# A change to a kernel

A Trainium2 kernel in raw Bass. Each change is traced through the code before it is run; then its result is given, and at the end why.

## The inputs

From the reference program:

~~~python
D_MODEL = 1024
BATCH = 1
SEQ = 256
DEPTH = 2
DEC_BATCH = 8
DEC_SEQ = 4
PAST_LEN = 2048
PAGE_SIZE = 128
D_MIX = D_MODEL
D_A = D_MIX // 4
D_B = D_MIX // 4
D_C = D_MIX // 4
D_D = D_MIX - D_A - D_B - D_C
CONV_A_W = 31
CONV_C_W = 3
CHUNK = 128
N_HEADS_B = 4
HD_B = D_B // N_HEADS_B
POOL_WINDOWS = (2, 4, 8, 16)
N_POOL_GROUPS = 4
POOL_GC = D_D // N_POOL_GROUPS
POOL_PAST = 15
D_IN = 2 * D_A + 2 * D_B + 3 * D_C + D_D
SPLIT_POINTS = (D_A, 2 * D_A, 2 * D_A + D_B, 2 * D_A + 2 * D_B, 2 * D_A + 2 * D_B + D_C,
                2 * D_A + 2 * D_B + 2 * D_C, 2 * D_A + 2 * D_B + 3 * D_C)
D_FF = (7 * D_MODEL) // 2
N_EXPERTS = 8
TOP_K = 2
MOE_BLOCK = 128
N_DENSE = (DEPTH + 1) // 2
N_MOE = DEPTH // 2
ALPHA = (2.0 * DEPTH) ** 0.25
BETA = (8.0 * DEPTH) ** -0.25
LN_EPS = 1e-5
kernel_name = "hymba_conv_gmlp_pool_deepnorm_decode"
~~~

The reference program's inputs, by name, type and shape:

~~~text
x_prompt: float32 [1, 256, 1024]
x_sample: float32 [8, 4, 1024]
state_conv_a: float32 [2, 8, 30, 256]
state_conv_c: float32 [2, 8, 2, 256]
state_pool_d: float32 [2, 8, 15, 256]
ln_in_g: float32 [1024]
ln_in_b: float32 [1024]
w_in: float32 [2, 1024, 2048]
conv_a_w: float32 [2, 31, 256]
conv_a_b: float32 [2, 256]
ln_a_g: float32 [2, 256]
ln_a_b: float32 [2, 256]
ln_v_g: float32 [2, 256]
ln_v_b: float32 [2, 256]
w_s: float32 [2, 4, 128, 128]
b_s: float32 [2, 4, 128]
conv_c_w: float32 [2, 3, 256]
w_pool: float32 [2, 4, 64, 64]
pool_scale: float32 [2, 256]
w_out: float32 [2, 1024, 1024]
ln_mix_g: float32 [2, 1024]
ln_mix_b: float32 [2, 1024]
w_ff_gate: float32 [1, 1024, 3584]
w_ff_up: float32 [1, 1024, 3584]
w_ff_down: float32 [1, 3584, 1024]
w_router: float32 [1, 1024, 8]
w_e_gate: float32 [1, 8, 1024, 3584]
w_e_up: float32 [1, 8, 1024, 3584]
w_e_down: float32 [1, 8, 3584, 1024]
ln_ffn_g: float32 [2, 1024]
ln_ffn_b: float32 [2, 1024]
~~~

## The kernel

This version passes the check below. Parts that the changes do not touch are left out, as marked.

~~~python
from contextlib import ExitStack
import numpy as np
import concourse.bass as bass
from concourse import mybir
ALU = mybir.AluOpType
ACT = mybir.ActivationFunctionType
AX_X = mybir.AxisListType.X
F32 = mybir.dt.float32
F32R = mybir.dt.float32r
I32 = mybir.dt.int32
P = 128
DEPTH, D_MODEL, SEQ, DEC_BATCH, DEC_SEQ = 2, 1024, 256, 8, 4
# ... lines 13 to 23 left out
TT = 3
TC = TOKENS + 2
XW = 304
TILE_ROWS = [P, P, TOKENS - 2 * P]
SLOTS = 6
SPLIT = 3
FPC = 2
# ... lines 31 to 60 left out
LN_AT = {n: sum(LN_BLOCKS[m] for m in LNS[:i]) for i, n in enumerate(LNS)}
def vec_at(name, layer=None):
    if layer is None:
        return {"ln_in_g": 0, "ln_in_b": KB}[name]
    at = 2 * KB + layer * VEC_LAYER
# ... lines 66 to 71 left out
    at = 0
# ... lines 73 to 77 left out
def build(nc, t_in, t_out):
    ctx = ExitStack()
    with ctx:
# ... lines 81 to 124 left out
        bank = [ctx.enter_context(nc.psum_tensor(f"bank{i}", [P, 512], F32)) for i in range(8)]
# ... lines 126 to 133 left out
        at = 0
        acc_a_w, at = part(work, at, MB, TC)
        sig_w, at = part(work, at, MB, TC)
        gv_w, at = part(work, at, MB, TC)
        gu_w, at = part(work, at, MB, TC)
        cc_w, at = part(work, at, MB, TC)
        acc_a, sig, gv, gu, cc = (v[:, :, 0:TOKENS] for v in (acc_a_w, sig_w, gv_w, gu_w, cc_w))
        vn, at = part(work, at, MB, TOKENS)
        sq_s, at = part(work, at, MB, TOKENS)
        acc_c, at = part(work, at, MB, LEN_C)
        sum_a, at = part(work, at, MB, LEN_D)
        sum_b, at = part(work, at, MB, LEN_D)
        v_tok, at = part(work, at, TT, MB * P)
# ... lines 147 to 167 left out
        at = 0
        gate_e, at = part(work, at, 2, GC)
# ... lines 170 to 176 left out
        h_tok_hi = over_work("h_tok_hi", [P, TT, D_MODEL])
        h_tok_lo = over_work("h_tok_lo", [P, TT, D_MODEL])
        sel = over_work("sel", [P, TT, 2 * W])
        at = 0
# ... lines 181 to 184 left out
        y_hi = [nc.alloc_sbuf_tensor_at(f"y_hi{e}", [P, KB, W], F32R, offset=o) for e, o in enumerate((ext_at, h_at))]
        y_lo = [nc.alloc_sbuf_tensor_at(f"y_lo{e}", [P, KB, W], F32R, offset=o + 4 * KB * W)
                for e, o in enumerate((ext_at, h_at))]
# ... lines 188 to 196 left out
        slot_gate, at = part(ybuf, at, 2)
        item_pos, at = part(ybuf, at, TT, N_ITEMS)
        item_gate, at = part(ybuf, at, TT, N_ITEMS)
        logit, at = part(ybuf, at, TT, N_EXPERTS)
        logit_t, at = part(ybuf, at, TOKENS)
        key, at = part(ybuf, at, TT, N_EXPERTS)
        hot1, at = part(ybuf, at, TT, N_EXPERTS)
        hot2, at = part(ybuf, at, TT, N_EXPERTS)
        chosen, at = part(ybuf, at, TT, N_EXPERTS)
        cand_pos, at = part(ybuf, at, TT, CAND)
        cand_gate, at = part(ybuf, at, TT, CAND)
        col, at = part(ybuf, at, 8, TT)
        counts, at = part(ybuf, at, N_EXPERTS)
        is_extra, at = part(ybuf, at, CAND)
        extra_rank, at = part(ybuf, at, CAND)
        picked, at = part(ybuf, at, MAX_EXTRA, CAND)
        tmp, at = part(ybuf, at, max(MAX_EXTRA, CAND) * CAND)
        tab_f, at = part(ybuf, at, 1 + MAX_EXTRA)
# ... lines 215 to 220 left out
        before = const("before")
# ... lines 222 to 246 left out
        h_turned, h_tok_hi_done, h_tok_lo_done = sem("h_turned"), sem("h_tok_hi_done"), sem("h_tok_lo_done")
# ... lines 248 to 273 left out
        for layer in range(DEPTH):
            for j, c in enumerate(Z_CHUNKS):
                stream.append((t_in["w_in"][layer, 0, c], z_ready, 16 * layer + FPC * (j + 1)))
            for j, c in enumerate(OUT_CHUNKS):
# ... lines 278 to 302 left out
        item_place = {c: p for p, c in enumerate(item_chunks)}
# ... lines 304 to 322 left out
        TURNS = [(0, 0), (1, 0), (0, 1), (1, 1), (2, 0), (2, 1)]
        block = ctx.enter_context(nc.Block())
        @block.sync
        def _(sp):
# ... lines 327 to 330 left out
            for c, (src, _, _) in enumerate(stream):
# ... lines 332 to 341 left out
            def load_item(i, expert):
                for p, (kind, g, half) in enumerate(item_chunks):
# ... lines 344 to 368 left out
        def _(pe):
            mm = nc.tensor.matmul
            def ln_sums(name, x, sq, ready):
# ... lines 372 to 394 left out
                for t in range(TT):
                    rows = TILE_ROWS[t]
# ... lines 397 to 400 left out
            def w_parts(out, c, at, hi, lo, first, last):
                slot = cut_no(c) % SPLIT
                w1, w2 = w_hi[slot][:, at:at + P], w_lo[slot][:, at:at + P]
                for n, (w, x) in enumerate(((w1, hi), (w1, lo), (w2, hi))):
                    ins = mm(out, w, x, start=(first and n == 0), stop=(last and n == 2), skip_group_check=True)
                return ins
            def z_first(layer, c0, norm):
                if layer == 0:
                    slot = cut_no(c0) % SPLIT
                    pe.wait_ge(bias_lo, 1)
                    for turn, (w, x) in enumerate(((w_hi, x_hi), (w_lo, x_hi), (w_hi, x_lo))):
# ... lines 412 to 456 left out
            def mixer(layer, c0, norm):
# ... lines 458 to 526 left out
                for n, d in enumerate(EARLY):
# ... lines 528 to 531 left out
                for n, d in enumerate(EARLY):
# ... lines 533 to 547 left out
            def dense(c0, norm):
                first = [(which, f) for which in range(2) for f in range(FPC)]
                pe.wait_ge(lo_done, cut_no(c0) + 2)
                pe.wait_ge(bias_lo, DEFERRED.index("mix0") + 1)
                for k in range(KB):
# ... lines 553 to 557 left out
                    for which, f in first:
# ... lines 559 to 561 left out
                            last.then_inc(up_ready if which else gate_ready, 1)
                for g in range(1, GROUPS):
                    for which, ready in ((0, gate_ready), (1, up_ready)):
                        c = c0 + 2 * g + which
                        pe.wait_ge(lo_done, cut_no(c) + 1)
                        for f in range(FPC * g, FPC * (g + 1)):
                            if f >= 3 and which == 0:
                                pe.wait_ge(act_done, f - 2)
                            for k in range(KB):
                                last = w_parts(bank[2 * (f % 3) + which][:, 0:TC], c,
                                               k * FPC * P + f % FPC * P, x_hi[:, k, 0:TC], x_lo[:, k, 0:TC],
                                               k == 0, k == KB - 1)
                            last.then_inc(ready, 1)
                c0 += 2 * GROUPS
                def down(f, d):
                    at = f % 2 * TOKENS
                    return w_parts(bank[(6 + d) % 8][:, 0:TOKENS], c0 + f // FPC, f % FPC * D_MODEL + d * P,
                                   ad_hi[:, at:at + TOKENS], ad_lo[:, at:at + TOKENS], f == 0, f == FB - 1)
                for f in range(FB - FPC):
                    if f % FPC == 0:
                        pe.wait_ge(lo_done, cut_no(c0 + f // FPC) + 1)
                    pe.wait_ge(act_lo_done, f + 1)
                    for d in (0, 1, 4, 5, 6, 7, 2, 3) if f == 0 else range(KB):
                        if f == 0 and d in (4, 6, 2):
                            pe.wait_ge(act_done, FB - {4: 2, 6: 1, 2: 0}[d])
                        last = down(f, d)
                    last.then_inc(down_chunk, 1)
                pe.wait_ge(lo_done, cut_no(c0 + GROUPS - 1) + 1)
                pe.wait_ge(act_lo_done, FB)
                for d in range(KB):
                    for f in range(FB - FPC, FB):
                        last = down(f, d)
                    last.then_inc(proj_ready, 1)
                return c0 + GROUPS
            pe.wait_ge(ones_ready, 1)
            norm = ln_sums("in", h, sq_l, lambda b: pe.wait_ge(x_in[b // 4], 16))
            next(norm)
            c, norm = mixer(0, 0, norm)
            c = dense(c, norm)
            norm = ln_sums("ffn0", r, sq_l, lambda b: pe.wait_ge(r_ready, KB + b + 1))
            next(norm)
            c, norm = mixer(1, c, norm)
            def raw_logits(first, last):
                for k in range(first, last):
                    ins = mm(bank[0][0:N_EXPERTS, 0:TOKENS], router_g[:, k, :], r[:, k, :], start=(k == 0),
                             stop=(k == KB - 1))
                return ins
            pe.wait_ge(router_set, 4)
            mm(bank[1][:, 96:96 + N_EXPERTS], ones[:, :], router_bias[:, :], start=True, stop=True).then_inc(bias_logits, 1)
            next(norm)
            raw_logits(0, 4)
            next(norm)
            raw_logits(4, KB).then_inc(logits_ready, 1)
            def turn_tokens(t, k):
                rows = TILE_ROWS[t]
                return nc.tensor.transpose(bank[2 + 2 * t + k // 4][0:rows, k % 4 * P:(k % 4 + 1) * P],
                                           h[:, k, t * P:t * P + rows], ident)
            for k in range(KB):
                pe.wait_ge(ln_out, LN_AT["mix1"] + k + 1)
                if k == 4:
                    pe.wait_ge(logits_out, 1)
                    for t in range(TT):
                        rows = TILE_ROWS[t]
                        last = nc.tensor.transpose(bank[1][0:rows, 64 + t * 8:64 + t * 8 + 8],
                                                   logit_t[0:8, t * P:t * P + rows], ident[0:8, 0:8])
                    last.then_inc(logits_turned, 1)
                for t in range(2):
                    last = turn_tokens(t, k)
                    if k % 4 == 3:
                        last.then_inc(h_turned, 1)
            for half in range(2):
                for k in range(4 * half, 4 * half + 4):
                    last = turn_tokens(2, k)
                last.then_inc(h_turned, 1)
            pe.wait_ge(chosen_ready, 1)
            all_chosen = chosen.rearrange("p t e -> p (t e)")
            mm(bank[1][:, 0:24], before[:, :], all_chosen[:, 0:24], start=True, stop=False, skip_group_check=True)
            mm(bank[1][:, 8:24], ones[:, :], all_chosen[:, 0:16], start=False, stop=False, skip_group_check=True)
            mm(bank[1][:, 16:24], ones[:, :], all_chosen[:, 0:8], start=False, stop=True,
               skip_group_check=True).then_inc(pos_ready, 1)
# ... lines 642 to 652 stand in the diff
                last.then_inc(gathered, 1)
            def gather_one(n, half):
                pe.wait_ge(sel_ready, PAIRS + n - N_EXPERTS + 1)
                for k in range(4 * half, 4 * half + 4):
                    for t in range(TT):
                        for rows in (h_tok_hi, h_tok_lo):
                            last = mm(bank[2 + half][:, k % 4 * W:(k % 4 + 1) * W],
                                      rows[:, t, k * P:(k + 1) * P], sel[:, t, 0:W],
                                      start=(t == 0 and rows is h_tok_hi), stop=(t == TT - 1 and rows is h_tok_lo))
                last.then_inc(gathered, 1)
            def parts(out, hi, lo, w_at, columns, first, last):
                slot = (CUT0 + w_at) % SPLIT
                for n, (x, w) in enumerate(((hi, w_hi), (hi, w_lo), (lo, w_hi))):
                    ins = mm(out, x, w[slot][:, columns], start=(first and n == 0), stop=(last and n == 2),
# ... lines 667 to 677 stand in the diff
            def item(i, e, x_from, n_scat, after, x_next=None):
                def hidden(kind, g):
                    out = bank[2 * (g % 2) + (kind == "up")][:, 0:GC]
                    for half in range(2):
                        p = item_place[kind, g, half]
                        if kind == "gate" and g == 0:
                            pe.wait_ge(x_lo_done, x_from + (half + 1 if after == "one" else 2 * half + 2))
                        pe.wait_ge(lo_done, i * CPI + CUT0 + p + 1)
                        for k in range(KB // 2):
                            kk = half * (KB // 2) + k
                            last = parts(out, xs_hi[:, e, kk, :], xs_lo[:, e, kk, :], p, slice(k * GC, (k + 1) * GC),
                                         kk == 0, kk == KB - 1)
                        last.then_inc(chunk_done, 1)
                def turn(g):
                    pe.wait_ge(e_act, i * E_GROUPS + g + 1)
                    for f in range(GB):
                        last = nc.tensor.transpose(bank[6][:, f * W:(f + 1) * W], gate_e[:, g % 2, f * P:(f + 1) * P],
                                                   ident)
                    last.then_inc(a_turned, 1)
                def down(g, half):
                    p = item_place["down", g, half]
                    pe.wait_ge(a_lo_done, i * E_GROUPS + g + 1)
                    pe.wait_ge(lo_done, i * CPI + CUT0 + p + 1)
                    for f in range(GB // 2):
                        ff = half * (GB // 2) + f
                        for d in range(2):
                            at = f * D_MODEL + d * 512
                            last = parts(bank[4 + d][:, :], a_hi[g % 2][:, ff, :], a_lo[g % 2][:, ff, :], p,
                                         slice(at, at + 512), g == 0 and ff == 0,
                                         g == E_GROUPS - 1 and ff == GB - 1)
                    last.then_inc(chunk_done, 1)
                hidden("gate", 0)
                pe.wait_ge(sel_w_ready, i + 1)
                pe.wait_ge(added, (n_scat + 1) * KB)
                for t in range(TT):
                    rows = TILE_ROWS[t]
                    last = nc.tensor.transpose(bank[7][:, t * P:t * P + rows], sel_w[0:rows, t, :], ident[0:rows, 0:rows])
                last.then_inc(sel_turned, 1)
                hidden("up", 0)
                for g in range(1, E_GROUPS):
                    if g >= 2:
                        pe.wait_ge(e_act, i * E_GROUPS + g - 1)
                    hidden("gate", g)
                    turn(g - 1)
                    hidden("up", g)
                    down(g - 1, 0)
                    if g == E_GROUPS - 1:
                        turn(g)
                    down(g - 1, 1)
                if after == "pair":
                    gather_pair(x_next, 0)
                    gather_pair(x_next, 1)
                if after == "one":
                    gather_one(i + 1, 0)
                for half in range(2):
                    down(E_GROUPS - 1, half)
                if after == "pair":
                    for q in (2, 3):
                        pe.wait_ge(x_lo_done, 4 * x_next + q - 1)
                        gather_pair(x_next, q)
                if after == "one":
                    gather_one(i + 1, 1)
                if after == "hold":
                    return
                pe.wait_ge(scat_ready, i + 1)
                of = (0, 1) if after == "pair" else (e,)
                for d in range(KB):
                    if d % 4 == 0:
                        pe.wait_ge(y_lo_done, i * 2 + d // 4 + 1)
                    if d == 5 and after == "pair":
                        pe.wait_ge(x_lo_done, 4 * x_next + 3)
                    if d == 6 and after == "pair":
                        pe.wait_ge(x_lo_done, 4 * x_next + 4)
                    if d == 5 and after == "one":
                        pe.wait_ge(x_lo_done, 4 * PAIRS + 2 * (i + 1 - N_EXPERTS) + 1)
                    if d == 6 and after == "one":
                        pe.wait_ge(x_lo_done, 4 * PAIRS + 2 * (i + 1 - N_EXPERTS) + 2)
                    if d == 7:
                        pe.wait_ge(added, (n_scat + 1) * KB + 1)
                    out = bank[SCATTER_BANKS[d]][:, 0:TOKENS]
# ... lines 758 to 772 left out
        def _(act):
# ... lines 774 to 913 left out
            for n, (t, half) in enumerate(TURNS):
                rows = TILE_ROWS[t]
# ... lines 916 to 918 left out
                A(h_tok_hi[0:rows, t, half * 512:(half + 1) * 512], bank[2 + 2 * t + half][0:rows, :],
                  ACT.Copy).then_inc(h_tok_hi_done, 1)
            act.wait_ge(route, 5)
            A(col[:, 2, :], col[:, 2, :], ACT.Exp).then_inc(exp_done, 1)
# ... lines 923 to 934 left out
            def item(i, e, after, x_next=None, n_items=None):
# ... lines 936 to 960 left out
                if n_items is None:
# ... lines 962 to 987 left out
        def _(dve):
# ... lines 989 to 1000 left out
            def cut(c):
                n = cut_no(c)
                dve.wait_ge(hi_done, n + 1)
                V.tensor_tensor(w_lo[n % SPLIT][:, :], ring[c % SLOTS][:, :], w_hi[n % SPLIT][:, :].bitcast(F32),
                                ALU.subtract).then_inc(lo_done, 1)
            def bias_parts(bias):
                n = DEFERRED_BIAS.index(bias)
                dve.wait_ge(bias_hi, n + 1)
                V.tensor_tensor(x_lo[:, :, TOKENS:TOKENS + 1], vec[:, bias:bias + KB].unsqueeze(2),
                                x_hi[:, :, TOKENS:TOKENS + 1].bitcast(F32), ALU.subtract).then_inc(bias_lo, 1)
            def scaled_lo(name, x, g, b):
                dve.wait_ge(in_hi_done, in_cuts(name) + b + 1)
                V.scalar_tensor_tensor(out=x_lo[:, b, 0:TOKENS], in0=x[:, b, :], scalar=vec[:, g + b:g + b + 1],
                                       in1=x_hi[:, b, 0:TOKENS].bitcast(F32), op0=ALU.mult,
                                       op1=ALU.subtract).then_inc(in_lo_done, 1)
# ... lines 1016 to 1032 left out
            def ln_variance(name):
# ... lines 1034 to 1036 left out
                for t in range(TT):
                    rows = TILE_ROWS[t]
# ... lines 1039 to 1046 left out
            def residual(use, before, order=range(KB), summed=None):
                dve.wait_ge(ln_out, LN_AT[before] + KB)
                r_sum = r_sums[use]
                for n, d in enumerate(order):
# ... lines 1051 to 1054 left out
                    if summed is not None and 0 < n < KB - 1:
# ... lines 1056 to 1060 left out
            def mixer(layer, c0):
# ... lines 1062 to 1108 left out
                def pooling():
# ... lines 1110 to 1123 left out
                    def less_token(b):
                        start, ramp = POOL_PAST, POOL_PAST
                        per = inv[:, b, SEQ:SEQ + 1]
                        V.scalar_tensor_tensor(out=dd[:, b, ramp:SEQ], in0=sum_b[:, b, start + ramp:start + SEQ], scalar=per,
                                               in1=ext_d[:, b, start + ramp:start + SEQ], op0=ALU.mult, op1=ALU.subtract)
                        V.scalar_tensor_tensor(out=sample_cols(dd[:, b, :]),
                                               in0=samples_of(sum_b, b, POOL_PAST, POOL_PAST, POOL_PAST + DEC_SEQ), scalar=per,
                                               in1=samples_of(ext_d, b, POOL_PAST, POOL_PAST, POOL_PAST + DEC_SEQ),
                                               op0=ALU.mult, op1=ALU.subtract)
# ... lines 1133 to 1135 left out
                        V.tensor_tensor(dd[:, b, 0:ramp], dd[:, b, 0:ramp], ext_d[:, b, start:start + ramp],
                                        ALU.subtract).then_inc(pooled, 1)
# ... lines 1138 to 1177 left out
                def taps(first, last):
                    for tap in range(first, last):
# ... lines 1180 to 1270 left out
            def hidden_lo(f):
                dve.wait_ge(act_hi_done, f + 1)
                at = f % 2 * TOKENS
                V.tensor_tensor(ad_lo[:, at:at + TOKENS], act_d[:, f, :], ad_hi[:, at:at + TOKENS].bitcast(F32),
                                ALU.subtract).then_inc(act_lo_done, 1)
# ... lines 1276 to 1283 left out
                    normalise("mix0", r)
                if g == 3:
                    hidden_lo(0)
                    hidden_lo(1)
                for f in range(FPC * g, FPC * (g + 1)):
                    dve.wait_ge(up_ready, f + 1)
                    V.tensor_tensor(up_w[:, f % 2, :], bank[2 * (f % 3) + 1][:, 0:TC], rstd_bc[:, :],
                                    ALU.mult).then_inc(up_scaled, 1)
                    dve.wait_ge(silu_done, f + 1)
                    dve.wait_ge(up_scaled, f + 1)
                    V.scalar_tensor_tensor(out=act_d[:, f, :], in0=up_w[:, f % 2, 0:TOKENS],
                                           scalar=up_w[:, f % 2, TOKENS:TOKENS + 1], in1=gate_d[:, f % 2, :],
                                           op0=ALU.add, op1=ALU.mult).then_inc(act_done, 1)
                    cut(DENSE_AT + 3 + f)
            for g in range(GROUPS):
                for f in range(FPC * g, FPC * (g + 1)):
                    if f >= 2:
                        hidden_lo(f)
                if g == 1:
                    bias_parts(vec_at("ln_ffn_b", 0))
                if g:
                    cut(DOWN_AT + g + 2)
            residual(1, "mix0", range(KB), 1)
            centre_and_lo("ffn0", r, vec_at("ln_ffn_g", 0))
            ln_variance("ffn0")
            cut(DOWN_AT + GROUPS + 2)
            keep_rstd("ffn0")
            mixer(1, DOWN_AT + GROUPS)
            residual(2, "ffn0", D_ORDER, 2)
            ln_centre("mix1", r)
            dve.wait_ge(bias_logits, 1)
            V.tensor_copy(router_b[:, 0, :], bank[1][:, 96:96 + N_EXPERTS]).then_inc(router_set, 1)
            ln_variance("mix1")
            def ln_scale_mix1(first, last):
                for b in range(first, last):
                    V.tensor_tensor(h[:, b, :], r[:, b, :], bank[7][:, 0:TOKENS], ALU.mult).then_inc(ln_xn, 1)
            dve.wait_ge(ln_spread, LNS.index("mix1") + 1)
            ln_scale_mix1(0, 4)
            steps = [0]
            def step(ins):
                steps[0] += 1
                ins.then_inc(route, 1)
                dve.wait_ge(route, steps[0])
            def over_experts(v):
                return v.unsqueeze(2).broadcast_to([P, TT, N_EXPERTS])
            rank8 = const("rank8").unsqueeze(1).broadcast_to([P, TT, N_EXPERTS])
            step(V.memset(logit[:, :, :], 0.0))
            dve.wait_ge(logits_ready, 1)
            V.tensor_copy(logit_t[0:N_EXPERTS, :], bank[0][0:N_EXPERTS, 0:TOKENS]).then_inc(logits_out, 1)
            ln_scale_mix1(4, 7)
            dve.wait_ge(logits_turned, 1)
            dve.wait_ge(router_set, 5)
            dve.wait_ge(ln_rs, LNS.index("mix1") + 1)
            for t in range(TT):
                rows, at = TILE_ROWS[t], 64 + t * N_EXPERTS
                last = V.scalar_tensor_tensor(out=logit[0:rows, t, :], in0=bank[1][0:rows, at:at + N_EXPERTS],
                                              scalar=rstd_tok[0:rows, t:t + 1], in1=router_b[0:rows, 0, :],
                                              op0=ALU.mult, op1=ALU.add)
            last.then_inc(route, 1)
            steps[0] += 1
            ln_scale_mix1(7, KB)
            dve.wait_ge(route, steps[0])
            def top(values, hot, best):
                V.tensor_reduce(best, values, AX_X, ALU.max).then_inc(chosen_top, 1)
                tops[0] += 1
                dve.wait_ge(chosen_top, tops[0])
                for ins in (
                    lambda: V.tensor_tensor(key[:, :, :], values, over_experts(best), ALU.is_equal),
                    lambda: V.tensor_tensor(key[:, :, :], key[:, :, :], rank8, ALU.mult),
                    lambda: V.tensor_reduce(col[:, 7, :], key[:, :, :], AX_X, ALU.max),
                    lambda: V.tensor_tensor(hot, key[:, :, :], over_experts(col[:, 7, :]), ALU.is_equal),
                ):
                    ins().then_inc(chosen_top, 1)
                    tops[0] += 1
                    dve.wait_ge(chosen_top, tops[0])
            tops = [0]
            top(logit[:, :, :], hot1[:, :, :], col[:, 0, :])
            step(V.scalar_tensor_tensor(out=logit[:, :, :], in0=hot1[:, :, :], scalar=-3.0e38, in1=logit[:, :, :],
                                        op0=ALU.mult, op1=ALU.add))
            top(logit[:, :, :], hot2[:, :, :], col[:, 1, :])
# ... lines 1364 to 1376 stand in the diff
            step(V.scalar_tensor_tensor(out=item_p, in0=bank[1][:, 0:24].rearrange("p (t e) -> p t e", t=TT),
                                        scalar=1.0, in1=chosen[:, :, :], op0=ALU.add, op1=ALU.mult))
            step(V.tensor_scalar(item_p, item_p, -1.0, None, ALU.add))
            def select(*columns):
                for e, column in enumerate(columns):
                    for t in range(TT):
                        rows = TILE_ROWS[t]
                        last = V.tensor_scalar(sel[0:rows, t, e * W:(e + 1) * W], const("slot")[0:rows, :],
# ... lines 1385 to 1390 stand in the diff
            step(V.tensor_tensor(col[:, 5, :], col[:, 4, :], col[:, 2, :], ALU.mult))
            item_g = item_gate[:, :, 0:N_EXPERTS]
            step(V.tensor_tensor(item_g, hot1[:, :, :], over_experts(col[:, 4, :]), ALU.mult))
            step(V.tensor_tensor(hot2[:, :, :], hot2[:, :, :], over_experts(col[:, 5, :]), ALU.mult))
            step(V.tensor_tensor(item_g, item_g, hot2[:, :, :], ALU.add))
            dve.wait_ge(counts_ready, 1)
            step(V.tensor_copy(counts[:, :], bank[0][:, 300:308]))
            def extra_items():
                for d in range(KB):
                    V.tensor_scalar(r[:, d, :], h[:, d, :], ALPHA, None, ALU.mult).then_inc(r_start, 1)
                    yield
                for m in range(LEVELS):
                    a = m * N_EXPERTS
                    V.tensor_scalar(is_extra[:, a:a + N_EXPERTS], counts[:, :], float((m + 1) * W), None, ALU.is_gt)
                    V.tensor_scalar(cand_pos[:, :, a:a + N_EXPERTS], item_p, -float((m + 1) * W), None, ALU.add)
                    step(V.tensor_copy(cand_gate[:, :, a:a + N_EXPERTS], item_g))
                    yield
                square = tmp[:, 0:CAND * CAND].rearrange("p (a b) -> p a b", a=CAND)
                step(V.tensor_tensor(square, const("earlier", CAND),
                                     is_extra[:, :].unsqueeze(1).broadcast_to([P, CAND, CAND]), ALU.mult))
                yield
                step(V.tensor_reduce(extra_rank[:, :], square, AX_X, ALU.add))
                yield
                step(V.tensor_tensor(picked[:, :, :], extra_rank[:, :].unsqueeze(1).broadcast_to([P, MAX_EXTRA, CAND]),
                                     const("extra_no").unsqueeze(2).broadcast_to([P, MAX_EXTRA, CAND]), ALU.is_equal))
                yield
                step(V.tensor_tensor(picked[:, :, :], picked[:, :, :],
                                     is_extra[:, :].unsqueeze(1).broadcast_to([P, MAX_EXTRA, CAND]), ALU.mult))
                yield
                for src, dst in ((cand_pos, item_pos), (cand_gate, item_gate)):
                    for t in range(TT):
                        prod = tmp[:, 0:MAX_EXTRA * CAND].rearrange("p (a b) -> p a b", a=MAX_EXTRA)
                        step(V.tensor_tensor(prod, picked[:, :, :],
                                             src[:, t, :].unsqueeze(1).broadcast_to([P, MAX_EXTRA, CAND]), ALU.mult))
                        yield
                        step(V.tensor_reduce(dst[:, t, N_EXPERTS:N_EXPERTS + MAX_EXTRA], prod, AX_X, ALU.add))
                        yield
                    step(V.memset(dst[:, :, N_ITEMS - 1:N_ITEMS], 0.0))
                    yield
                prod = tmp[:, 0:MAX_EXTRA * CAND].rearrange("p (a b) -> p a b", a=MAX_EXTRA)
                step(V.tensor_tensor(prod, picked[:, :, :],
                                     const("cand_expert").unsqueeze(1).broadcast_to([P, MAX_EXTRA, CAND]), ALU.mult))
                yield
                step(V.tensor_reduce(tab_f[:, 1:1 + MAX_EXTRA], prod, AX_X, ALU.add))
                yield
                step(V.tensor_reduce(tab_f[:, 0:1], is_extra[:, :], AX_X, ALU.add))
                yield
                step(V.tensor_scalar(tab_f[:, 0:1], tab_f[:, 0:1], float(N_EXPERTS), None, ALU.add))
                yield
                V.tensor_copy(table[0:1, :], tab_f[0:1, :]).then_inc(table_ready, 1)
            def pair_lo(p, q):
                dve.wait_ge(x_hi_done, 4 * p + q + 1)
                V.tensor_tensor(xs_lo[:, :, 2 * q:2 * q + 2, :],
                                bank[2 + q % 2][:, :].rearrange("p (k e n) -> p e k n", k=2, e=2),
                                xs_hi[:, :, 2 * q:2 * q + 2, :].bitcast(F32), ALU.subtract).then_inc(x_lo_done, 1)
            def tokens_lo(n, half):
                dve.wait_ge(x_hi_done, 4 * PAIRS + 2 * (n - N_EXPERTS) + half + 1)
                V.tensor_tensor(xs_lo[:, 1, 4 * half:4 * half + 4, :],
                                bank[2 + half][:, :].rearrange("p (k n) -> p k n", k=4),
                                xs_hi[:, 1, 4 * half:4 * half + 4, :].bitcast(F32), ALU.subtract).then_inc(x_lo_done, 1)
            for q in range(4):
                pair_lo(0, q)
            def item(i, e, n_scat, after, x_next=None, n_items=None, beside=iter(())):
                for t in range(TT):
                    rows = TILE_ROWS[t]
                    last = V.tensor_scalar(sel_w[0:rows, t, :], const("slot")[0:rows, :],
                                           item_pos[0:rows, t, bass.ds(i, 1)], item_gate[0:rows, t, bass.ds(i, 1)],
                                           ALU.is_equal, ALU.mult)
                last.then_inc(sel_w_ready, 1)
                for p in range(CPI + 1):
                    for kind, g in before_split(p):
                        if kind == "act":
                            dve.wait_ge(e_silu, i * E_GROUPS + g + 1)
                            dve.wait_ge(chunk_done, i * CPI + SPLIT + item_place["up", g, 1] + 1)
                            V.tensor_tensor(gate_e[:, g % 2, :], gate_e[:, g % 2, :], bank[2 * (g % 2) + 1][:, :],
                                            ALU.mult).then_inc(e_act, 1)
                            if g == 0:
                                dve.wait_ge(sel_turned, i + 1)
                                V.tensor_scalar(scat[e][:, :], bank[7][:, 0:TOKENS], 0.0, None, ALU.is_gt)
                                V.tensor_reduce(slot_gate[:, e:e + 1], bank[7][:, 0:TOKENS], AX_X, ALU.max).then_inc(scat_ready, 1)
# ... lines 1471 to 1474 left out
                        if kind == "parts":
                            dve.wait_ge(a_hi_done, i * E_GROUPS + g + 1)
                            V.tensor_tensor(a_lo[g % 2], bank[6][:, :].rearrange("p (f n) -> p f n", f=GB),
                                            a_hi[g % 2].bitcast(F32), ALU.subtract).then_inc(a_lo_done, 1)
                    if CUT_AHEAD <= p < CPI:
                        dve.wait_ge(hi_done, i * CPI + CUT0 + p + 1)
                        V.tensor_tensor(w_lo[(CUT0 + p) % SPLIT][:, :], ring[(START + p) % SLOTS][:, :],
                                        w_hi[(CUT0 + p) % SPLIT][:, :].bitcast(F32), ALU.subtract).then_inc(lo_done, 1)
# ... lines 1483 to 1489 left out
                def cut_next():
                    for p in range(CUT_AHEAD):
                        dve.wait_ge(hi_done, i * CPI + CPI + CUT0 + p + 1)
                        V.tensor_tensor(w_lo[(CUT0 + p) % SPLIT][:, :], ring[(START + p) % SLOTS][:, :],
                                        w_hi[(CUT0 + p) % SPLIT][:, :].bitcast(F32), ALU.subtract).then_inc(lo_done, 1)
                if n_items is None:
# ... lines 1496 to 1499 left out
                for half in range(2):
                    dve.wait_ge(y_hi_done, i * 2 + half + 1)
                    V.scalar_tensor_tensor(out=y_lo[e][:, 4 * half:4 * half + 4, :],
# ... lines 1503 to 1505 left out
                                           op1=ALU.subtract).then_inc(y_lo_done, 1)
# ... lines 1507 to 1535 left out
        def _(pool):
# ... lines 1537 to 1577 left out
            for layer in range(DEPTH):
# ... lines 1579 to 1599 left out
                if layer + 1 == DEPTH:
                    pool.wait_ge(st_v, 64 * DEPTH)
                    pool.wait_ge(ln_xn, LN_AT["mix1"] + KB)
                    for v in (h_tok_hi, h_tok_lo, sel):
# ... lines 1604 to 1618 left out
def constants():
# ... lines 1620 to 1627 left out
    c["valid"] = np.stack([np.arange(P) < n for n in TILE_ROWS], 1)
    c["upper"] = (np.arange(P) >= 64)[:, None]
    c["extra_no"] = np.tile(np.arange(MAX_EXTRA), (P, 1))
    c["earlier"] = np.tile(np.tril(np.ones((CAND, CAND)), -1).reshape(-1), (P, 1))
# ... lines 1632 to 1638 left out
    rows = np.concatenate([x["x_prompt"].reshape(SEQ, D_MODEL), x["x_sample"].reshape(N_SAMPLE, D_MODEL)])
# ... lines 1640 to 1675 left out
~~~

## The check

Each version is built for the chip and then run in the instruction-level simulator with its race detector on. The run must end, and the outputs must be finite and agree with the reference within bounds. A version can fail by a data race, a semaphore race, a deadlock, NaN or inf, wrong values, a read of memory that it has not written, or a refusal by the build. The simulator fills memory that was never written with NaN and refuses most reads of bytes that still belong to an earlier tile.

## Change 1, to the kernel above

~~~diff
--- before.py
+++ after.py
@@ -642,11 +642,13 @@
             for s in range(TT):
                 last = mm(bank[0][:, 300:308], ones[:, :], chosen[:, s, :], start=(s == 0), stop=(s == TT - 1))
             last.then_inc(counts_ready, 1)
-            def gather_pair(p, q):
+            def gather_pair(p, q, first=False):
                 pe.wait_ge(sel_ready, p + 1)
                 for k in range(2 * q, 2 * q + 2):
                     for t in range(TT):
                         for rows in (h_tok_hi, h_tok_lo):
+                            if first and k % 4 == 0 and rows is h_tok_lo:
+                                pe.wait_ge(h_tok_lo_done, 6 if k else t + 2)
                             last = mm(bank[2 + q % 2][:, k % 2 * 2 * W:(k % 2 + 1) * 2 * W],
                                       rows[:, t, k * P:(k + 1) * P], sel[:, t, :],
                                       start=(t == 0 and rows is h_tok_hi), stop=(t == TT - 1 and rows is h_tok_lo))
@@ -667,11 +669,12 @@
                              skip_group_check=True)
                 return ins
             pe.wait_ge(pad_ready, 3)
-            pe.wait_ge(h_tok_lo_done, 6)
+            pe.wait_ge(h_tok_hi_done, 6)
+            pe.wait_ge(h_tok_lo_done, 2)
             for q in range(4):
                 if q >= 2:
                     pe.wait_ge(x_lo_done, q - 1)
-                gather_pair(0, q)
+                gather_pair(0, q, True)
             pe.sem_inc(chunk_done, SPLIT)
             pe.sem_inc(added, PAIRS * KB)
             pe.sem_inc(scattered, (PAIRS - 1) * KB)
@@ -1364,13 +1367,16 @@
             step(V.tensor_tensor(chosen[:, :, :], hot1[:, :, :], hot2[:, :, :], ALU.add))
             valid = over_experts(const("valid"))
             V.tensor_tensor(chosen[:, :, :], chosen[:, :, :], valid, ALU.mult).then_inc(chosen_ready, 1)
+            step(V.tensor_tensor(col[:, 2, :], col[:, 1, :], col[:, 0, :], ALU.subtract))
             dve.wait_ge(pad_ready, 3)
-            for n, (t, half) in enumerate(TURNS):
-                dve.wait_ge(h_tok_hi_done, n + 1)
-                rows, at = TILE_ROWS[t], slice(half * 512, (half + 1) * 512)
-                V.tensor_tensor(h_tok_lo[0:rows, t, at], bank[2 + 2 * t + half][0:rows, :],
-                                h_tok_hi[0:rows, t, at].bitcast(F32), ALU.subtract).then_inc(h_tok_lo_done, 1)
-            step(V.tensor_tensor(col[:, 2, :], col[:, 1, :], col[:, 0, :], ALU.subtract))
+            def tokens_low(*turns):
+                for n in turns:
+                    t, half = TURNS[n]
+                    dve.wait_ge(h_tok_hi_done, n + 1)
+                    rows, at = TILE_ROWS[t], slice(half * 512, (half + 1) * 512)
+                    V.tensor_tensor(h_tok_lo[0:rows, t, at], bank[2 + 2 * t + half][0:rows, :],
+                                    h_tok_hi[0:rows, t, at].bitcast(F32), ALU.subtract).then_inc(h_tok_lo_done, 1)
+            tokens_low(0, 2)
             dve.wait_ge(pos_ready, 1)
             dve.wait_ge(chosen_ready, 1)
             item_p = item_pos[:, :, 0:N_EXPERTS]
@@ -1385,6 +1391,7 @@
                                                item_pos[0:rows, t, column], None, ALU.is_equal)
                 last.then_inc(sel_ready, 1)
             select(slice(0, 1), slice(1, 2))
+            tokens_low(1, 4, 3, 5)
             dve.wait_ge(exp_done, 1)
             step(V.tensor_scalar(col[:, 3, :], col[:, 2, :], 1.0, None, ALU.add))
             step(V.reciprocal(col[:, 4, :], col[:, 3, :]))
~~~

### Trace

1. The diff, hunk by hunk.
 - `gather_pair` gains `first=False`. When it is set, the PE waits on `h_tok_lo_done` ahead of some matmuls that read `h_tok_lo`. Output banks are 2 and 3.
 - Before the first gathers, `wait_ge(h_tok_lo_done, 6)` becomes `h_tok_hi_done >= 6` and `h_tok_lo_done >= 2`. The calls pass `True`.
 - On DVE the `col[:, 2, :]` subtraction moves ahead of the `pad_ready` wait. The six `h_tok_lo` subtractions become `tokens_low`, first called with turns 0 and 2.
 - After `select(...)`, `tokens_low(1, 4, 3, 5)` does the rest.

2. Which increment stands for which tile? `TURNS = [(0, 0), (1, 0), (0, 1), (1, 1), (2, 0), (2, 1)]`. The DVE order 0, 2, 1, 4, 3, 5 gives this `h_tok_lo_done` table:
 - 1: (t0, half 0)
 - 2: (t0, half 1)
 - 3: (t1, half 0)
 - 4: (t2, half 0)
 - 5: (t1, half 1)
 - 6: (t2, half 1)
 
 All six come from DVE. The Trainium skill's PSUM page states that VectorE's queue is strict FIFO, and each increment is attached to its producing instruction, so a count of m means the first m entries are complete.

3. Do the PE waits cover each read? The wait condition is `first and k % 4 == 0 and rows is h_tok_lo`, with value `6 if k else t + 2`.
 - q=0, k=0: t=0 waits 2 and reads columns 0:128 of t0, complete at 1. t=1 waits 3, exactly (t1, half 0). t=2 waits 4, exactly (t2, half 0).
 - q=0, k=1 and q=1, k=2 and 3: no wait. The columns reach 512, all half 0, and the PE's stream has already passed count 4.
 - q=2, k=4: t=0 waits 6 before its first low read, so all of half 1 is present. k=5 and q=3 follow in the same stream.
 
 No low read precedes its producer.

4. High reads: `rows is h_tok_hi` comes first for each t, with no wait in the loop. The new `pe.wait_ge(h_tok_hi_done, 6)` stands ahead of the loop, and ACT makes six increments, one per turn. The old path obtained this through DVE; the new one is direct. Closed by that line.

5. Padding rows: the matmuls read `rows[:, t, ...]` on all 128 partitions, while t=2 writes only `TILE_ROWS[2]` rows. The padding comes from the pool loop over `h_tok_hi, h_tok_lo, sel`. `pe.wait_ge(pad_ready, 3)` is kept, and on DVE `dve.wait_ge(pad_ready, 3)` still precedes both `tokens_low` calls and `select`. The postponed stores therefore cannot land under a later memset of that loop.

6. Could the PE overwrite a bank that DVE has still to read? Turned tokens lie in `bank[2 + 2 * t + half]`: t0 in 2 and 3, t1 in 4 and 5, t2 in 6 and 7. The gathers write `bank[2 + q % 2]`, banks 2 and 3 only. DVE's reads of those two are turns 0 and 2, exactly the first two increments, and `pe.wait_ge(h_tok_lo_done, 2)` precedes any gather. ACT's reads of them end before `h_tok_hi_done` reaches 6. That is why turn 2 was pulled ahead of turn 1.

7. Banks 4 to 7 are still being read by DVE while gathers q=0 and q=1 run. The PE writes only 2 and 3 there; the skill's PSUM page counts a collision per bank and quadrant, so different banks are safe. The first later use of 4 to 7 is in `item` (`bank[4 + d]`, `bank[6]`, `bank[7]`, and `hidden` on 2 × (g % 2)). All of that follows q=2 in the PE stream, whose k=4 wait of 6 ends the low reads. Closed.

8. ACT against DVE on one bank: `tokens_low` waits `h_tok_hi_done >= n + 1` before reading turn n's bank. The sequence of waits is 1, 3, 2, 5, 4, 6. It is not monotone, but a smaller threshold after a larger one simply passes. ACT runs in `TURNS` order, so count n+1 means turn n's ACT read and its `h_tok_hi` write are complete.

9. The moved `col` subtraction: which `route` value does ACT's `act.wait_ge(route, 5)` see? The memset is 1, the logits increment 2, the -3.0e38 step 3, the `chosen` sum 4, and the `col[:, 2, :]` subtraction 5. In the old text it was also fifth, since the subtractions between did not touch `route`. Its inputs `col[:, 0, :]` and `col[:, 1, :]` come from `top`, whose instructions are each waited on through `chosen_top`. `col[:, 2, :]` has no printed DVE access until `dve.wait_ge(exp_done, 1)`, so the in-place Exp is ordered on both sides.

10. The neighbouring in-place `chosen` multiplication has no `step`. The subtraction after it uses only `col`, and `dve.wait_ge(chosen_ready, 1)` still precedes DVE's next use of `chosen`. Closed.

11. Is there a cycle? The PE issues the position and count matmuls before the gathers, so DVE's `pos_ready` and `counts_ready` do not depend on them. The first gather waits `sel_ready >= 1`, produced by `select` after `pos_ready`. In mid group the PE then waits for 3 and 4, which DVE supplies from `tokens_low(1, 4, 3, 5)`. That call waits only for `h_tok_hi_done`. ACT makes all six of those before its `route` wait, and DVE reaches route 5 without needing ACT's later work. At q=2, `x_lo_done >= 1` needs `pair_lo(0, 0)`, after ACT's split of the first gather; count 6 has already been passed on DVE by then. ACT's lines between Exp and `item` are left out. From the printed waits no cycle forms.

12. Does a wait in the middle of an accumulation group disturb it? k=0 opens with `start` on t=0 high and closes on t=2 low; the PE issues no other matmul between. The k=1 start clears bits after the k=0 group is finished, leaving its data, as the skill's PSUM page says bits and not data are cleared. Bank 2 is rewritten at q=2 only after `x_lo_done >= 1`, bank 3 at q=3 after 2. Unchanged.

13. Semaphore meaning: PE thresholds 2, 3, 4 and 6 each match one increment by one engine, with no clear in the printed lines. Later `gather_pair(x_next, ...)` calls use `first=False`, adding no stale waits. Any other waiter on `h_tok_lo_done` at a partial count would be among the omitted lines; none is printed.

14. Earlier progress: ACT may now store the first gathered quarter while DVE still works on turns 3 and 5. Those DVE instructions read banks 5 and 7 and `h_tok_hi`, and write `h_tok_lo`, both of which the gathers still need. The full placement of `xs_hi` is left out. No printed line makes these overlap.

15. Weighing: operands and dtypes are the former ones, with no new storage. The riskiest new access is the gather write into banks 2 and 3 with four low subtractions outstanding; `tokens_low(0, 2)` paired with `pe.wait_ge(h_tok_lo_done, 2)` closes it, and the 3, 4 and 6 waits close the data reads. The forecast is a pass, with a little doubt for the omitted ACT lines.

Verdict before the run: it passes the check (chance of passing: 90 in 100).

### Result

The version passed the check. It also gave the right result on a Trainium2 chip.

## Why change 1 passed

A near version failed with a data race:

~~~text
PsumBankConflict: PSUM bank conflict (core 0): PE WRITE(bank3) and the earlier DVE READ(bank3) both use PSUM bank 3, partitions 0-31, and nothing orders them: the earlier instruction is DVE instruction #667 and engine PE is only synchronized with DVE instructions through #666.
Prior Instruction I-12567 : DVE TensorTensor wait:S[h_tok_hi_done]>=3 out=[dt.float32r@h_tok_lo_51_set+512:[[3072, 128], [1, 512]]] in=[dt.float32@bank3_set:[[512, 128], [1, 512]], dt.float32@h_tok_hi_50_set+512:[[3072, 128], [1, 512]]] op=AluOpType.subtract  update:S[h_tok_lo_done]++1
[cut]
~~~

From that version to this one:

~~~diff
--- before.py
+++ after.py
@@ -645,9 +645,9 @@
             def gather_pair(p, q, first=False):
                 pe.wait_ge(sel_ready, p + 1)
-                if first:
-                    pe.wait_ge(h_tok_lo_done, 3 if q < 2 else 6)
                 for k in range(2 * q, 2 * q + 2):
                     for t in range(TT):
                         for rows in (h_tok_hi, h_tok_lo):
+                            if first and k % 4 == 0 and rows is h_tok_lo:
+                                pe.wait_ge(h_tok_lo_done, 6 if k else t + 2)
                             last = mm(bank[2 + q % 2][:, k % 2 * 2 * W:(k % 2 + 1) * 2 * W],
                                       rows[:, t, k * P:(k + 1) * P], sel[:, t, :],
@@ -670,4 +670,5 @@
                 return ins
             pe.wait_ge(pad_ready, 3)
+            pe.wait_ge(h_tok_hi_done, 6)
             pe.wait_ge(h_tok_lo_done, 2)
             for q in range(4):
@@ -1376,5 +1377,5 @@
                     V.tensor_tensor(h_tok_lo[0:rows, t, at], bank[2 + 2 * t + half][0:rows, :],
                                     h_tok_hi[0:rows, t, at].bitcast(F32), ALU.subtract).then_inc(h_tok_lo_done, 1)
-            tokens_low(0, 1)
+            tokens_low(0, 2)
             dve.wait_ge(pos_ready, 1)
             dve.wait_ge(chosen_ready, 1)
@@ -1391,5 +1392,5 @@
                 last.then_inc(sel_ready, 1)
             select(slice(0, 1), slice(1, 2))
-            tokens_low(4, 2, 3, 5)
+            tokens_low(1, 4, 3, 5)
             dve.wait_ge(exp_done, 1)
             step(V.tensor_scalar(col[:, 3, :], col[:, 2, :], 1.0, None, ALU.add))
~~~

The riskiest place is PSUM. `gather_pair(0, q, True)` writes `bank[2 + q % 2]` while DVE still has turned tokens to read from `bank[2 + 2 * t + half]`. Banks 2 and 3 hold turns 0 and 2, so `tokens_low(0, 2)` makes those reads the first two `h_tok_lo_done` increments, and `pe.wait_ge(h_tok_lo_done, 2)` covers both before any gather. The later waits 3, 4 and 6 match the `h_tok_lo` tiles each matmul reads.

The near version shows what this order prevents. It ran turns 0, 1, 4, 2, 3, 5, so the bank 3 read, turn 2, was the fourth increment. Its instruction carries `wait:S[h_tok_hi_done]>=3` and reads `bank3_set`. For q < 2 the PE waited only for 3. The message says the same: PE "is only synchronized with DVE instructions through #666", while the bank 3 reader is #667. The q=1 gather writes bank 3.

The deciding rule is a skill page's: two engines must not touch one PSUM bank and quadrant unordered. The message applies it to bank 3, partitions 0-31. The numbers come from the code.

The trace in hindsight. The forecast was right. Step 6 decided it: banks 2 and 3 are read by the first two increments, and the PE waits for 2. Step 3's thresholds 2, 3, 4 and 6 recount correctly against the order 0, 2, 1, 4, 3, 5, as does the fifth `route` increment in step 9.

Step 7 is false where it lists, among uses of banks 4 to 7, "and `hidden` on 2 × (g % 2)": `bank[2 * (g % 2) + (kind == "up")]` gives banks 0 to 3. Its conclusion stands for the printed uses, which follow the wait for 6.

Steps 11, 13 and 14 leaned on left-out lines: ACT's work after Exp, other waiters, the placement of `xs_hi`. The pass settles these for the simulated run.

To carry over. When a block of PSUM reads is split or reordered so that matmuls may start early, list the bank behind each semaphore count in the new order, and check that the writer's wait covers the last read of every bank it overwrites, as well as the data it reads.
